# A change to a kernel

A Trainium2 kernel in Tile for eight cores. Each change is traced through the code before it is run; then its result is given, and at the end why.

## The inputs

From the reference program:

~~~python
D_MODEL = 2048
BATCH = 1
SEQ = 256
DEPTH = 1
HEAD_DIM = 128
N_HEAD_SLOTS = 8
DILATED_GROUPS = ((128, 1), (512, 4), (2048, 16))
N_GROUPS = len(DILATED_GROUPS)
ATTN_WIDTH = N_HEAD_SLOTS * HEAD_DIM
POOL_WINDOWS = (2, 4, 8, 16)
N_POOL_GROUPS = len(POOL_WINDOWS)
POOL_WIDTH = D_MODEL // 2
POOL_GROUP = POOL_WIDTH // N_POOL_GROUPS
N_BRANCHES = 2
SPLIT_SIZES = (N_GROUPS * ATTN_WIDTH,
               N_GROUPS * ATTN_WIDTH,
               N_GROUPS * ATTN_WIDTH,
               ATTN_WIDTH,
               POOL_WIDTH,
               POOL_WIDTH,
               N_BRANCHES * D_MODEL)
IN_WIDTH = sum(SPLIT_SIZES)
DEEPNORM_ALPHA = (2.0 * DEPTH) ** 0.25
DEEPNORM_BETA = (8.0 * DEPTH) ** -0.25
LN_EPS = 1e-5
NEG_INF = -1e30
kernel_name = "hybrid_dilated_attn_pool_gated_deepnorm"
_drawn_inputs = setup_float32
def setup_float32(seed: int = 0) -> dict:
    key = jax.random.key(0)
    ks = jax.random.split(key, 11)
    f32 = jnp.float32
    x = jax.random.normal(ks[0], (BATCH, SEQ, D_MODEL), f32)
    w_in = jax.random.normal(ks[1], (DEPTH, D_MODEL, IN_WIDTH), f32) * D_MODEL ** -0.5
    b_gate = jax.random.normal(ks[2], (DEPTH, N_BRANCHES * D_MODEL), f32) * 0.02
    w_pool = jax.random.normal(ks[3], (DEPTH, N_POOL_GROUPS, POOL_GROUP, POOL_GROUP), f32) * POOL_GROUP ** -0.5
    pool_scale = 1.0 + 0.02 * jax.random.normal(ks[4], (DEPTH, POOL_WIDTH), f32)
    w_proj_attn = jax.random.normal(ks[5], (DEPTH, ATTN_WIDTH, D_MODEL), f32) * ATTN_WIDTH ** -0.5 * DEEPNORM_BETA
    w_proj_pool = jax.random.normal(ks[6], (DEPTH, POOL_WIDTH, D_MODEL), f32) * POOL_WIDTH ** -0.5 * DEEPNORM_BETA
    w_out = jax.random.normal(ks[7], (DEPTH, D_MODEL, D_MODEL), f32) * D_MODEL ** -0.5 * DEEPNORM_BETA
    ln_gamma = 1.0 + 0.02 * jax.random.normal(ks[8], (DEPTH, D_MODEL), f32)
    ln_beta = 0.02 * jax.random.normal(ks[9], (DEPTH, D_MODEL), f32)
    return {"x": x, "w_in": w_in, "b_gate": b_gate, "w_pool": w_pool, "pool_scale": pool_scale,
            "w_proj_attn": w_proj_attn, "w_proj_pool": w_proj_pool, "w_out": w_out,
            "ln_gamma": ln_gamma, "ln_beta": ln_beta}
def setup_float32(seed=0):
    import zlib
    import numpy as np
    out = dict(_drawn_inputs(seed))
    spreads = {}
    factors = {'b_gate': 8.0,
     'pool_scale': 8.0,
     'w_proj_attn': 3.109,
     'ln_gamma': 2.862,
     'ln_beta': 2.783}
    for name, (base, spread) in spreads.items():
        noise = np.random.default_rng([zlib.crc32(name.encode()), seed]).standard_normal(out[name].shape)
        drawn = base * np.exp(spread * noise) if base else spread * noise
        out[name] = __import__('jax').numpy.asarray(drawn.astype(out[name].dtype))
    for name, factor in factors.items():
        out[name] = (out[name] * factor).astype(out[name].dtype)
    return out
def setup_inputs():
    return {k: jnp.asarray(v).astype(jnp.bfloat16) for k, v in setup_float32(0).items()}
~~~

## The kernel

This version passes the check below.

~~~python
import concourse.bass as bass
import concourse.tile as tile
from concourse import mybir
from concourse.libnrt import (
    TRN2_NUM_CORES_PER_NODE as NODE,
    PhysicalAddress,
    get_dma_mask_from_physical,
    logical_to_physical_core_id,
)
F32 = mybir.dt.float32
BF16 = mybir.dt.bfloat16
I32 = mybir.dt.int32
ACTF = mybir.ActivationFunctionType
ALU = mybir.AluOpType
AX = mybir.AxisListType
ET = mybir.EngineType
ALPHA = 2.0 ** 0.25
EPS = 1e-5
SCALE = 128.0 ** -0.5
ALLC = ("core_a", "core_b", "hbm")
def input_shard_spec():
    return {
        "w_pool": (None, ("core_a", "core_b"), None, "hbm"),
        "pool_scale": (None, ALLC),
        "w_proj_attn": (None, None, ALLC),
        "w_proj_pool": (None, None, ALLC),
        "w_out": (None, None, ALLC),
        "ln_gamma": (None, ALLC),
        "ln_beta": (None, ALLC),
    }
def kernel(tc, ins, outs):
    nc = tc.nc
    x, w_in, out = ins["x"], ins["w_in"], outs[0]
    wcol = w_in[0].rearrange("(k p) (n c) -> p k n c", p=128, c=256)
    with (
        tc.sbuf_pool(name="sb", bufs=1) as sb,
        tc.sbuf_pool(name="wp", bufs=4) as wp,
        tc.psum_pool(name="ps", bufs=1) as ps,
        tc.manual_schedule(engines={ET.PE, ET.SP, ET.Activation, ET.Pool, ET.DVE}),
    ):
        def S(shape, dt, name):
            return sb.tile(shape, dt, name=name)
        def P(shape, dt, tag, name):
            return ps.tile(shape, dt, name=name, tag=tag)
        mm = nc.tensor.matmul
        x_sb = [S([128, 2, 256], BF16, f"x{i}") for i in range(2)]
        xT = [S([128, 2, 256], BF16, f"xT{i}") for i in range(2)]
        xq = S([128, 128], BF16, "xq")
        xTq = S([128, 128], BF16, "xTq")
        every_q = S([128, 8, 128], BF16, "every_q")
        xo = S([128, 256], BF16, "xo")
        xTo = S([128, 256], BF16, "xTo")
        xTh = S([128, 256], BF16, "xTh")
        every_x = S([128, 8, 2, 128], BF16, "every_x")
        xres = S([128, 2, 256], BF16, "xres")
        wpool = S([128, 2, 128], BF16, "wpool")
        gam = S([128, 256], BF16, "gam")
        bet = S([128, 256], BF16, "bet")
        prm = S([128, 5], BF16, "prm")
        cmf = S([128, 2, 4, 256], BF16, "cmf")
        va = S([128, 2, 2, 128], BF16, "va")
        vb = S([128, 2, 128], BF16, "vb")
        uo = S([128, 2, 128], BF16, "uo")
        pks = S([128, 2, 256], BF16, "pks")
        every_ya = S([128, 8, 256], BF16, "every_ya")
        every_yp = S([128, 8, 256], BF16, "every_yp")
        every_m = [[S([128, 8, 128], BF16, f"every_m{j}{t}") for t in range(2)] for j in range(2)]
        every_st = [S([128, 8, 6], F32, f"every_st{t}") for t in range(2)]
        every_o = [[S([128, 2, 256], BF16, f"every_o{t}{d}") for d in range(4)] for t in range(2)]
        shared = [every_q, every_x, cmf, va, vb, uo, pks, every_ya, every_yp, *every_m[0], *every_m[1], *every_st, *every_o[0], *every_o[1]]
        ident = S([128, 128], BF16, "ident")
        ones = S([128, 512], BF16, "ones")
        nc.gpsimd.memset(ones[:], 1.0)
        nc.gpsimd.affine_select(ident[:], ones[:, 0:128], [[-1, 128]], ALU.is_equal, 0.0, base=0, channel_multiplier=1)
        def ld_x(eng, i):
            eng.dma_start(out=x_sb[i][:], in_=x[0, :, i * 256:(i + 1) * 256].rearrange("(t p) c -> p t c", p=128))
        def arms(engines):
            for arm in tc.SwitchCoreId(engines, n=4 * NODE):
                phys = [logical_to_physical_core_id(lg, arm.node_id_4 & 1, trn_type="TRN2") for lg in range(NODE)]
                lg = phys.index(arm.pa.phys)
                yield arm, phys, lg, lg % 8
        wdma = nc.sync.dma_start
        w0 = [wp.tile([128, 4, 2, 256] if i == 2 else [128, 2, 4, 256], BF16, name=("cm0", "cm1", "tm0", "cm2")[i], tag="w") for i in range(4)]
        ld_x(nc.sync, 0)
        for arm, phys, lg, rank in arms([ET.SP]):
            p_, h_ = divmod(rank, 2)
            c0, cz = h_ * 12 + p_, h_ * 8 + 36 + p_
            def static_cm(i, w):
                for kk in range(2):
                    wdma(out=w[:, kk, 0:3, :], in_=wcol[:, 2 * i + kk, c0:c0 + 9:4, :])
                wdma(out=w[:, :, 3, :], in_=wcol[:, 2 * i:2 * i + 2, cz, :])
            w = w0[0]
            wdma(out=w[:, 0, 0:3, :], in_=wcol[:, 0, c0:c0 + 9:4, :])
            wdma(out=w[:, :, 3, :], in_=wcol[:, 0:2, cz, :])
            ld_x(nc.sync, 1)
            wdma(out=xq[:], in_=x[0, h_ * 128:h_ * 128 + 128, 512 + p_ * 128:640 + p_ * 128])
            wdma(out=w[:, 1, 0:3, :], in_=wcol[:, 1, c0:c0 + 9:4, :])
            static_cm(1, w0[1])
            wdma(out=xo[:], in_=x[0, h_ * 128:h_ * 128 + 128, 1024 + p_ * 256:1280 + p_ * 256])
            t0_, dt_ = h_ * 8 + 24 + p_, h_ * 4 + 4
            for kk in range(4):
                wdma(out=w0[2][:, kk], in_=wcol[:, kk, t0_:t0_ + dt_ + 1:dt_, :])
            static_cm(2, w0[3])
        pid = nc.sync.partition_id()
        pair = pid // 2
        hb = pid % 2
        wt = dict(zip((("cm", 0), ("cm", 1), ("tm", 0), ("cm", 2)), w0))
        def ld_cm(i):
            w = wt["cm", i] = wp.tile([128, 2, 4, 256], BF16, name=f"cm{i}", tag="w")
            for kk in range(2):
                wdma(out=w[:, kk, 0:3, :], in_=wcol[:, 2 * i + kk, bass.ds(hb * 12 + pair, 3, step=4), :])
                if kk == 0:
                    wdma(out=w[:, :, 3, :], in_=wcol[:, 2 * i:2 * i + 2, bass.ds(hb * 8 + 36 + pair, 1), :].rearrange("p k n c -> p k (n c)"))
        def ld_tm(i):
            w = wt["tm", i] = wp.tile([128, 4, 2, 256], BF16, name=f"tm{i}", tag="w")
            wdma(out=w[:, :, 0, :], in_=wcol[:, 4 * i:4 * i + 4, bass.ds(hb * 8 + 24 + pair, 1), :].rearrange("p k n c -> p k (n c)"))
            wdma(out=w[:, :, 1, :], in_=wcol[:, 4 * i:4 * i + 4, bass.ds(hb * 12 + 28 + pair, 1), :].rearrange("p k n c -> p k (n c)"))
        def ld_g(i):
            w = wt["g", i] = wp.tile([128, 4, 2, 256], BF16, name=f"g{i}", tag="w")
            return [
                wdma(out=w[:, :, b, :], in_=wcol[:, 4 * i:4 * i + 4, bass.ds(pid + 48 + 8 * b, 1), :].rearrange("p k n c -> p k (n c)"))
                for b in range(2)]
        def ld_p(i):
            w = wt["p", i] = S([128, 8, 256], BF16, "p1") if i == 1 else wp.tile([128, 8, 256], BF16, name=f"p{i}", tag="w")
            src = (ins["w_proj_attn"][0], ins["w_proj_pool"][0], ins["w_out"][0, 0:1024], ins["w_out"][0, 1024:2048])[i]
            v = src.rearrange("(r p) d -> p r d", p=128)
            n = 4 if i < 2 else 2
            return [wdma(out=w[:, h:h + n, :], in_=v[:, h:h + n, :]) for h in range(0, 8, n)]
        def ld_small(i):
            if i == 0:
                for a in range(2):
                    wdma(out=wpool[:, a], in_=ins["w_pool"][0, 0, a * 128:(a + 1) * 128])
                for b in range(2):
                    wdma(out=prm[:, 2 * b:2 * b + 2],
                         in_=ins["b_gate"][0, b * 2048:(b + 1) * 2048].rearrange("(h j c) -> c h j", h=8, c=128)[:, bass.ds(pid, 1), :].rearrange("c h j -> c (h j)"))
                wdma(out=prm[:, 4:5], in_=ins["pool_scale"][0].rearrange("(c a) -> c a", a=1))
            elif i == 1:
                wdma(out=xres[:], in_=x[0].rearrange("(t p) (h c) -> p t h c", p=128, h=8)[:, :, bass.ds(pid, 1), :].rearrange("p t h c -> p t (h c)"))
            else:
                return [wdma(out=gam[:], in_=ins["ln_gamma"][0].partition_broadcast(128)),
                        wdma(out=bet[:], in_=ins["ln_beta"][0].partition_broadcast(128))]
        loads = [(ld_cm, i) for i in range(3, 8)] + [(ld_tm, i) for i in range(1, 4)] + [
            (ld_g, 0), (ld_g, 1), (ld_small, 0), (ld_g, 2), (ld_g, 3), (ld_p, 0), (ld_p, 1), (ld_p, 2), (ld_small, 1), (ld_p, 3)]
        def after(dmas, insts):
            for d in dmas:
                for i in insts:
                    tc.add_manual_dep(d.ins, i.ins.name, mybir.DependencyInfo(mybir.DependencyClass.Sync, mybir.DependencyReason.DATA),
                                      reason="keep the DMA queues free for an exchange")
        def load_next():
            nxt = loads.pop(0)
            dmas = nxt[0](*nxt[1:])
            if loads and loads[0][0] is ld_small:
                load_next()
            return dmas
        vpid = nc.vector.partition_id()
        Di = S([128, 256], I32, "Di")
        nc.gpsimd.iota(Di[:], [[-1, 256]], base=128, channel_multiplier=1)
        obi = S([128, 256], I32, "obi")
        nc.gpsimd.iota(obi[:], [[1, 256]], base=1, channel_multiplier=0)
        Bi = [S([128, 256], I32, f"Bi{b}") for b in range(2)]
        for b in range(2):
            nc.gpsimd.iota(Bi[b][:], [[1, 256]], base=-128 * b, channel_multiplier=-1)
        epst = S([128, 1], F32, "epst")
        nc.gpsimd.memset(epst[:], 4 * EPS)
        w4 = S([128, 4], F32, "w4")
        for g, w in enumerate((2, 4, 8, 16)):
            nc.gpsimd.memset(w4[:, g:g + 1], float(w))
        Df = S([128, 256], F32, "Df")
        mask = S([128, 3, 256], F32, "mask")
        ge = S([128, 256], F32, "ge")
        tmpi = S([128, 256], I32, "tmpi")
        tmpf = S([128, 256], F32, "tmpf")
        wv = S([128, 1], F32, "wv")
        rc = S([128, 256], F32, "rc")
        band = [S([128, 256], BF16, f"band{b}") for b in range(2)]
        Bf = S([128, 256], F32, "Bf")
        b1 = S([128, 256], F32, "b1")
        def const_a():
            nc.vector.tensor_copy(Df[:], Di[:])
            nc.vector.tensor_scalar(ge[:], Df[:], 0.0, None, ALU.is_ge)
            nc.vector.tensor_scalar(tmpf[:], Df[:], 128.0, None, ALU.is_le)
            nc.vector.tensor_tensor(mask[:, 0, :], ge[:], tmpf[:], ALU.mult)
        def const_b(g):
            nc.vector.tensor_scalar(tmpi[:], Di[:], (0, 3, 15)[g], None, ALU.bitwise_and)
            nc.vector.tensor_copy(tmpf[:], tmpi[:])
            nc.vector.scalar_tensor_tensor(mask[:, g, :], tmpf[:], 0.0, ge[:], ALU.is_equal, ALU.mult)
        def const_c():
            nc.vector.tensor_scalar(mask[:], mask[:], 1e30, -1e30, ALU.mult, ALU.add)
            nc.vector.tensor_copy(wv[:], w4[:, bass.ds(vpid // 2, 1)])
            nc.vector.tensor_copy(rc[:], obi[:])
            nc.vector.tensor_scalar(rc[:], rc[:], wv[:], None, ALU.min)
            nc.vector.reciprocal(rc[:], rc[:])
        def const_d(b):
            nc.vector.tensor_copy(Bf[:], Bi[b][:])
            nc.vector.tensor_scalar(b1[:], Bf[:], wv[:], None, ALU.is_lt)
            nc.vector.scalar_tensor_tensor(b1[:], Bf[:], 0.0, b1[:], ALU.is_ge, ALU.mult)
            nc.vector.tensor_tensor(b1[:], b1[:], rc[:], ALU.mult)
            nc.vector.scalar_tensor_tensor(band[b][:], Bf[:], 0.0, b1[:], ALU.is_equal, ALU.subtract)
        consts = [const_a, lambda: const_b(1), lambda: const_b(2), const_c, lambda: const_d(0), lambda: const_d(1)]
        with tc.collective(replica_groups=[list(range(8))], shared_outs=[t[:] for t in shared], sems=10) as cc:
            done = cc.sems[9]
            sent, sources = [], []
            def bcast(dst, src, k):
                inc = cc.remote_dma_broadcast_einops(dst, src, remote_sem=cc.sems[k], repeat="R p f -> S p R f", local_sem=done)
                sent.append(nc.gpsimd.remote_dma_broadcast_local_sem_inc)
                sources.append(src)
                cc.wait_inc(cc.sems[k], inc, acquire=[dst])
            def pair_exchange(k, plan, acquire):
                for arm in tc.SwitchCoreId([ET.Pool], n=4 * NODE):
                    phys = [logical_to_physical_core_id(lg, arm.node_id_4 & 1, trn_type="TRN2") for lg in range(NODE)]
                    lg = phys.index(arm.pa.phys)
                    moves = plan(lg % 2)
                    trs, used = [], 0
                    for to_mate, n, src, dst in moves:
                        pd = phys[lg ^ 1] if to_mate else phys[lg]
                        engines = ((1 << n) - 1) << used
                        used += n
                        assert get_dma_mask_from_physical(arm.pa.phys, pd) & engines == engines
                        pa = PhysicalAddress.from_phys(pd)
                        trs.append(bass.RemoteDMATransfer(
                            dma_engine_mask=engines, srcs=[src],
                            dsts=[bass.Dst(dst, rid=pa.rid, pnc=pa.pnc, write_sem=cc.sems[k].sem)],
                            alu_op=bass.HOSTGEN_ALU_COPY))
                    cc.remote_dma_fused(trs, local_sem=done)
                sent.append(16)
                sources.extend(src for _, _, src, _ in moves)
                cc.wait_inc(cc.sems[k], 16, acquire=acquire)
            px1 = P([128, 256], BF16, "b3", "px1k")
            pcm = [P([128, 2, 256], F32, f"b{s}", f"pcm{s}") for s in range(4)]
            po2 = [P([128, 256], F32, f"b{6 + t}", f"pout{t}") for t in range(2)]
            def xpose(i):
                px = P([128, 2, 256], BF16, "b5", f"px{i}")
                for kk in range(2):
                    for t in range(2):
                        nc.tensor.transpose(px[:, kk, t * 128:(t + 1) * 128], x_sb[i][:, t, kk * 128:(kk + 1) * 128], ident[:])
                nc.vector.tensor_copy(xT[i][:], px[:])
            px0 = [P([128, 128], BF16, f"b{4 + t}", f"px0{t}") for t in range(2)]
            def xpose0(kk, t, dst):
                nc.tensor.transpose(dst, x_sb[0][:, t, kk * 128:(kk + 1) * 128], ident[:])
            def xTk(k):
                if k < 4:
                    return xT[k // 2][:, k % 2, :]
                if k < 8:
                    return every_q[:, 2 * (k - 4):2 * (k - 4) + 2, :].rearrange("p a b -> p (a b)")
                p, kk = divmod(k - 8, 2)
                return every_x[:, 2 * p:2 * p + 2, kk, :]
            def xTt(k, t):
                return every_x[:, k // 2 * 2 - 8 + t, k % 2, :] if k >= 8 else xTk(k)[:, t * 128:(t + 1) * 128]
            def qshare():
                pxq = P([128, 128], BF16, "b4", "pxq")
                nc.tensor.transpose(pxq[:], xq[:], ident[:])
                nc.scalar.copy(xTq[:], pxq[:])
                bcast(every_q[:], xTq[:], 0)
            def xshare():
                pxo = P([128, 256], BF16, "b4", "pxo")
                for kk in range(2):
                    nc.tensor.transpose(pxo[:, kk * 128:(kk + 1) * 128], xo[:, kk * 128:(kk + 1) * 128], ident[:])
                nc.vector.tensor_copy(xTh[:], pxo[:])
            def xsend(mm_op):
                after([nc.vector.tensor_copy(xTo[:], xTh[:])], [mm_op])
                bcast(every_x[:].rearrange("p r k t -> p r (k t)"), xTo[:], 1)
            def run_consts(n):
                for _ in range(min(n, len(consts))):
                    consts.pop(0)()
            def warm(t, stop):
                mm(po2[t][:], ones[:, 0:128], ones[:, 0:256], start=True, stop=stop)
            for i in range(8):
                warm(i % 2, i < 6)
            nc.scalar.preload_act_table(ACTF.Exp)
            for t in range(2):
                xpose0(0, t, px0[t][:])
                (nc.scalar.copy if t else nc.vector.tensor_copy)(xT[0][:, 0, t * 128:(t + 1) * 128], px0[t][:])
            for t in range(2):
                xpose0(1, t, px1[:, t * 128:(t + 1) * 128])
            nc.vector.tensor_copy(xT[0][:, 1, :], px1[:])
            ptm = [P([128, 2, 2, 128], F32, f"b{4 + t}", f"ptm{t}") for t in range(2)]
            def tm_mm(i, ks=range(4)):
                for kk in ks:
                    k = 4 * i + kk
                    for t in range(2):
                        op = mm(ptm[t][:].rearrange("p a b c -> p (a b c)"), xTt(k, t),
                           wt["tm", i][:, kk].rearrange("p a b -> p (a b)"), start=(k == 0), stop=(k == 15))
                return op
            for i in range(8):
                for kk in range(2):
                    if i == 0 and kk == 1:
                        qshare()
                        xpose(1)
                    if i == 1 and kk == 1:
                        xshare()
                    if i == 0 and kk == 0:
                        for t in range(2):
                            for s in range(4):
                                for h in range(2):
                                    mm(pcm[s][:, h, t * 128:(t + 1) * 128], w0[0][:, 0, s, h * 128:(h + 1) * 128], xT[0][:, 0, t * 128:(t + 1) * 128],
                                       start=(t == 0 and h == 0), stop=False)
                        continue
                    for s in range(4):
                        for h in range(2):
                            mm(pcm[s][:, h, :], wt["cm", i][:, kk, s, h * 128:(h + 1) * 128], xTk(2 * i + kk),
                               start=False, stop=(i == 7 and kk == 1 and h == 1))
                run_consts(1)
                if i < 7:
                    load_next()
                if i == 1:
                    xsend(tm_mm(0))
                    load_next()
            cms = S([128, 2, 4, 256], BF16, "cms")
            after(load_next(), [(nc.vector.tensor_copy if s % 2 == 0 else nc.scalar.copy)(cms[:, :, s, :], pcm[s][:]) for s in range(4)])
            pair_exchange(2, lambda h: [
                (True, 8, cms[:, 1 - h].rearrange("p a b -> p (a b)"), cmf[:, h].rearrange("p a b -> p (a b)")),
                (False, 8, cms[:, h].rearrange("p a b -> p (a b)"), cmf[:, h].rearrange("p a b -> p (a b)")),
            ], [cmf[:]])
            tm_mm(1)
            load_next()
            tm_mm(2, range(0, 2))
            s0 = P([128, 3, 128], F32, "b2", "s0")
            for g in range(3):
                mm(s0[:, g, :], cmf[:, 0, g, 0:128], cmf[:, 1, g, 0:128], start=(g == 0), stop=(g == 2))
            s1a = P([128, 2, 256], F32, "b3", "s1a")
            s1b = P([128, 256], F32, "b1", "s1b")
            for g in range(3):
                mm(s1a[:, g, :] if g < 2 else s1b[:], cmf[:, 0, g, 128:256], cmf[:, 1, g, :], start=(g != 1), stop=(g != 0))
            tm_mm(2, range(2, 4))
            load_next()
            tm_mm(3)
            sm1 = S([128, 3, 256], F32, "sm1")
            sm0 = S([128, 3, 128], F32, "sm0")
            mx = S([128, 2], F32, "mx")
            e0 = S([128, 3, 128], BF16, "e0")
            e1 = S([128, 3, 256], BF16, "e1")
            den = S([128, 2], F32, "den")
            rden = S([128, 2], F32, "rden")
            nc.vector.scalar_tensor_tensor(sm0[:], s0[:], SCALE, mask[:, :, 128:256], ALU.mult, ALU.add)
            nc.vector.tensor_reduce(mx[:, 0:1], sm0[:], AX.XY, ALU.max, negate=True)
            nc.scalar.activation(e0[:], sm0[:], ACTF.Exp, bias=mx[:, 0:1], accum_out=den[:, 0:1])
            nc.vector.scalar_tensor_tensor(sm1[:, 0:2, :], s1a[:], SCALE, mask[:, 0:2, :], ALU.mult, ALU.add)
            nc.vector.scalar_tensor_tensor(sm1[:, 2, :], s1b[:], SCALE, mask[:, 2, :], ALU.mult, ALU.add)
            nc.vector.tensor_reduce(mx[:, 1:2], sm1[:], AX.XY, ALU.max, negate=True)
            nc.scalar.activation(e1[:], sm1[:], ACTF.Exp, bias=mx[:, 1:2], accum_out=den[:, 1:2])
            nc.vector.reciprocal(rden[:, 0:1], den[:, 0:1])
            nc.vector.tensor_scalar(e0[:], e0[:], rden[:, 0:1], None, ALU.mult)
            tms = [S([128, 2, 2, 128], BF16, f"tms{i}") for i in range(2)]
            tms_copies = [(nc.vector.tensor_copy if t == 0 else nc.scalar.copy)(tms[i][:, :, t, :], ptm[t][:, i]) for i in range(2) for t in range(2)]
            after(load_next()[1:], tms_copies[2:])
            def flat(ap):
                return ap.rearrange("p a b -> p (a b)")
            def plan_tm(h):
                moves = []
                for m in (True, False):
                    for i, dst in enumerate((va[:, 1], uo[:]) if h else (va[:, 0], vb[:])):
                        moves.append((m, 4, flat(tms[i][:, 1 - h if m else h]), flat(dst)))
                return moves
            pair_exchange(3, plan_tm, [va[:], vb[:], uo[:]])
            nc.vector.reciprocal(rden[:, 1:2], den[:, 1:2])
            nc.vector.tensor_scalar(e1[:], e1[:], rden[:, 1:2], None, ALU.mult)
            tz = S([128, 2, 256], F32, "tz")
            nc.scalar.activation(tz[:], cmf[:, :, 3, :], ACTF.Tanh, scale=0.5)
            sz = S([128, 2, 256], F32, "sz")
            nc.vector.scalar_tensor_tensor(sz[:], tz[:], 1.0, cmf[:, :, 3, :], ALU.add, ALU.mult)
            pg = [P([128, 2, 256], F32, f"b{j}", f"pg{j}") for j in range(2)]
            last_load = []
            def gate_mm(ks):
                for k in ks:
                    if k in (4, 10, 12):
                        last_load[:] = load_next()
                    for j in range(2):
                        for b in range(2):
                            mm(pg[j][:, b, :], wt["g", k // 4][:, k % 4, b, j * 128:(j + 1) * 128], xTk(k),
                               start=(k == 0 and b == 0), stop=(k == 15 and b == 1))
            gate_mm(range(0, 4))
            pt0 = P([128, 3, 256], BF16, "b2", "pt0")
            pt1 = P([128, 3, 128], BF16, "b3", "pt1")
            for g in range(3):
                nc.tensor.transpose(pt0[:, g, 0:128], e0[:, g, :], ident[:])
            for g in range(3):
                nc.tensor.transpose(pt0[:, g, 128:256], e1[:, g, 0:128], ident[:])
                nc.tensor.transpose(pt1[:, g, :], e1[:, g, 128:256], ident[:])
            at0 = S([128, 3, 256], BF16, "at0")
            at1 = S([128, 3, 128], BF16, "at1")
            nc.vector.tensor_copy(at0[:], pt0[:])
            nc.scalar.copy(at1[:], pt1[:])
            hprm = S([128, 5], F32, "hprm")
            nc.vector.tensor_scalar(hprm[:], prm[:], 0.5, None, ALU.mult)
            gate_mm(range(4, 6))
            pp = P([128, 256], F32, "b4", "pp")
            mm(pp[:, 0:128], uo[:, 0, :], band[0][:, 0:128], start=True, stop=False)
            mm(pp[:, 128:256], uo[:, 1, :], band[1][:, 128:256], start=False, stop=False)
            mm(pp[:, 128:144], uo[:, 0, :], band[0][:, 128:144], start=False, stop=True)
            pk = S([128, 256], BF16, "pk")
            pk_op = nc.scalar.mul(pk[:], pp[:], -1.0)
            pair_exchange(8, lambda h: [(m, 8, pk[:], pks[:, h]) for m in (True, False)], [pks[:]])
            after(load_next(), [pk_op])
            po = P([128, 256], F32, "b5", "po")
            vs = (va[:, 0], vb[:], va[:, 1])
            for g in range(3):
                mm(po[:], vs[g][:, 0, :], at0[:, g, :], start=(g == 0), stop=False)
            for g in range(3):
                mm(po[:, 128:256], vs[g][:, 1, :], at1[:, g, :], start=False, stop=(g == 2))
            ya = S([128, 256], BF16, "ya")
            nc.vector.scalar_tensor_tensor(ya[:], po[:], 0.5, sz[:, 0, :], ALU.mult, ALU.mult)
            bcast(every_ya[:], ya[:], 4)
            gate_mm(range(6, 10))
            py = P([128, 256], F32, "b2", "py")
            for a in range(2):
                mm(py[:], wpool[:, a, :], pks[:, a, :], start=(a == 0), stop=(a == 1))
            yp = S([128, 256], BF16, "yp")
            yp_op = nc.vector.scalar_tensor_tensor(yp[:], py[:], hprm[:, 4:5], sz[:, 1, :], ALU.mult, ALU.mult)
            bcast(every_yp[:], yp[:], 5)
            gate_mm(range(10, 12))
            after(last_load, [yp_op])
            gate_mm(range(12, 16))
            assert not loads
            tg = [S([128, 2, 256], F32, f"tg{j}") for j in range(2)]
            for j in range(2):
                for b in range(2):
                    nc.scalar.activation(tg[j][:, b, :], pg[j][:, b, :], ACTF.Tanh, bias=hprm[:, 2 * b + j:2 * b + j + 1], scale=0.5)
            nc.scalar.preload_act_table(ACTF.Abs_reciprocal_sqrt)
            pa = [[P([128, 128], F32, (("b5", "b4"), ("b0", "b5"))[t][j], f"pa{j}{t}") for t in range(2)] for j in range(2)]
            pb = [[P([128, 128], F32, (("b3", "b2"), ("b1", "b3"))[t][j], f"pb{j}{t}") for t in range(2)] for j in range(2)]
            ma = [[S([128, 128], F32, f"ma{j}{t}") for t in range(2)] for j in range(2)]
            mb = [[S([128, 128], F32, f"mb{j}{t}") for t in range(2)] for j in range(2)]
            mg = [[S([128, 128], BF16, f"mg{j}{t}") for t in range(2)] for j in range(2)]
            for t in range(2):
                nc.scalar.mul(po2[t][:], xres[:, t, :], 2 * ALPHA)
            for t in range(2):
                tk = slice(t * 128, (t + 1) * 128)
                for j in range(2):
                    for r in range(8):
                        mm(pa[j][t][:], wt["p", 0][:, r, j * 128:(j + 1) * 128], every_ya[:, r, tk], start=(r == 0), stop=(r == 7))
                    nc.vector.scalar_tensor_tensor(ma[j][t][:], tg[j][:, 0, tk], 1.0, pa[j][t][:], ALU.add, ALU.mult)
                    for r in range(8):
                        mm(pb[j][t][:], wt["p", 1][:, r, j * 128:(j + 1) * 128], every_yp[:, r, tk], start=(r == 0), stop=(r == 7))
                    nc.vector.scalar_tensor_tensor(mb[j][t][:], tg[j][:, 1, tk], 1.0, pb[j][t][:], ALU.add, ALU.mult)
                    mg_op = nc.vector.tensor_tensor(mg[j][t][:], mb[j][t][:], ma[j][t][:], ALU.add)
                    if t == j == 0:
                        after(last_load[2:], [mg_op])
                    bcast(every_m[j][t][:], mg[j][t][:], (0, 1, 6, 7)[2 * t + j])
            after(ld_small(2), [mg_op])
            y = [S([128, 256], F32, f"y{t}") for t in range(2)]
            st6 = [S([128, 6], F32, f"st6{t}") for t in range(2)]
            mv = [S([128, 2], F32, f"mv{t}") for t in range(2)]
            rs = [S([128, 1], F32, f"rs{t}") for t in range(2)]
            yb = [S([128, 256], BF16, f"yb{t}") for t in range(2)]
            for t in range(2):
                for j in range(2):
                    for r in range(8):
                        row = 2 * r + j
                        mm(po2[t][:], every_m[j][t][:, r, :], wt["p", 2 + row // 8][:, row % 8, :],
                           start=False, stop=(j == 1 and r == 7))
            seen = [S([128, 1], F32, f"seen{t}") for t in range(2)]
            def stats(t):
                nc.vector.bn_stats(st6[t][:], po2[t][:])
                bcast(every_st[t][:], st6[t][:], 4 + 4 * t)
            def see_stats(t):
                nc.vector.tensor_copy(seen[t][:], st6[t][:, 0:1])
            def aggr(t):
                nc.vector.bn_aggr(mv[t][:], every_st[t][:].rearrange("p a b -> p (a b)"))
                nc.scalar.activation(rs[t][:], mv[t][:, 1:2], ACTF.Abs_reciprocal_sqrt, bias=epst[:])
            def center(t):
                nc.vector.scalar_tensor_tensor(y[t][:], po2[t][:], mv[t][:, 0:1], gam[:], ALU.subtract, ALU.mult)
            def see_rs(t):
                nc.vector.tensor_copy(seen[t][:], rs[t][:])
            def finish(t, cols=slice(0, 256)):
                dst = every_o[t][0][:, 0, cols] if rank == 0 else yb[t][:, cols]
                nc.vector.scalar_tensor_tensor(dst, y[t][:, cols], rs[t][:], bet[:, cols], ALU.mult, ALU.add)
            pieces = ((slice(0, 112), slice(112, 256)), (slice(0, 64), slice(64, 256)))
            for arm, phys, lg, rank in arms([ET.Pool, ET.DVE, ET.Activation]):
                pd = phys[lg - rank]
                d, r = divmod(rank, 2)
                pa_ = PhysicalAddress.from_phys(pd)
                def send(t, cols=slice(0, 256)):
                    if rank == 0:
                        return
                    cc.remote_dma_fused([bass.RemoteDMATransfer(
                        dma_engine_mask=get_dma_mask_from_physical(arm.pa.phys, pd), srcs=[yb[t][:, cols]],
                        dsts=[bass.Dst(every_o[t][d][:, r, cols], rid=pa_.rid, pnc=pa_.pnc, write_sem=cc.sems[4 * t + d].sem)],
                        alu_op=bass.HOSTGEN_ALU_COPY)], local_sem=done)
                    mine.append(bin(get_dma_mask_from_physical(arm.pa.phys, pd)).count("1"))
                    mine_from.append(yb[t][:, cols])
                n_sent, n_sources, mine, mine_from = len(sent), len(sources), [], []
                stats(0)
                see_stats(0)
                aggr(0)
                center(0)
                see_rs(0)
                finish(0, pieces[0][0])
                send(0, pieces[0][0])
                stats(1)
                finish(0, pieces[0][1])
                send(0, pieces[0][1])
                see_stats(1)
                aggr(1)
                center(1)
                see_rs(1)
                for cols in pieces[1]:
                    finish(1, cols)
                    send(1, cols)
                cc.wait_inc(done, sum(sent) + sum(mine), acquire_for_writing=sources + mine_from, block_collective=True)
                del sent[n_sent:], sources[n_sources:]
                if rank == 0:
                    for t in range(2):
                        for dd in range(4):
                            total = sum(bin(get_dma_mask_from_physical(phys[lg + 2 * dd + i], pd)).count("1") for i in range(2) if dd or i)
                            cc.wait_inc(cc.sems[4 * t + dd], 2 * total, acquire=[every_o[t][dd][:]])
            for arm in tc.SwitchCoreId([ET.SP, ET.Pool], n=4 * NODE):
                phys = [logical_to_physical_core_id(lg, arm.node_id_4 & 1, trn_type="TRN2") for lg in range(NODE)]
                if phys.index(arm.pa.phys) % 8 == 0:
                    for t in range(2):
                        for d in (0, 2, 1, 3):
                            (nc.gpsimd if d == 1 else nc.sync).dma_start(
                                out=out[0, t * 128:(t + 1) * 128, d * 512:(d + 1) * 512],
                                in_=every_o[t][d][:].rearrange("p a b -> p (a b)"))
~~~

## The check

Each version is built for the chip and then run in the instruction-level simulator with its race detector on. The run must end, and the outputs must be finite and agree with the reference within bounds. A version can fail by a data race, a semaphore race, a deadlock, NaN or inf, wrong values, a read of memory that it has not written, or a refusal by the build. The simulator fills memory that was never written with NaN and refuses most reads of bytes that still belong to an earlier tile. Tile gives a tile its slot at its first write; tiles of one tag take their slots in the order in which the code first writes them, while other ready work may be reordered; a deadlock over slots is found when the kernel is built. The race detector takes semaphore waits and drains, with what follows from them, as order. Queue order serves between TensorE's matmuls and transposes, except in the row-tile case below; on another engine it does not order a compute instruction's write after an earlier compute instruction's read, whatever the distance. It also counts as data races, when nothing orders them, two engines on one PSUM bank and 32-partition quadrant, reads included; two matmuls from different row tiles of one tiling mode into one bank and quadrant; and two Pool instructions in which different Q7 cores both read or both write the same 16 partitions, the cores being counted from each operand's start partition. A wait on an engine's compute instruction covers its earlier compute instructions. Most reads of SBUF or PSUM bytes last written under another tensor's name are refused, padding included.

## Change 1, to the kernel above

~~~diff
--- before.py
+++ after.py
@@ -52,6 +52,7 @@
         xTo = S([128, 256], BF16, "xTo")
         xTh = S([128, 256], BF16, "xTh")
         every_x = S([128, 8, 2, 128], BF16, "every_x")
+        xTp = S([128, 8, 2, 128], BF16, "xTp")
         xres = S([128, 2, 256], BF16, "xres")
         wpool = S([128, 2, 128], BF16, "wpool")
         gam = S([128, 256], BF16, "gam")
@@ -97,9 +98,9 @@
             wdma(out=w[:, 1, 0:3, :], in_=wcol[:, 1, c0:c0 + 9:4, :])
             static_cm(1, w0[1])
             wdma(out=xo[:], in_=x[0, h_ * 128:h_ * 128 + 128, 1024 + p_ * 256:1280 + p_ * 256])
-            t0_, dt_ = h_ * 8 + 24 + p_, h_ * 4 + 4
-            for kk in range(4):
-                wdma(out=w0[2][:, kk], in_=wcol[:, kk, t0_:t0_ + dt_ + 1:dt_, :])
+            for kk in (0, 2):
+                for b, n in enumerate((h_ * 4 + 28 + p_, h_ * 16 + 24 + p_)):
+                    wdma(out=w0[2][:, kk:kk + 2, b, :], in_=wcol[:, kk:kk + 2, n, :])
             static_cm(2, w0[3])
         pid = nc.sync.partition_id()
         pair = pid // 2
@@ -113,8 +114,8 @@
                     wdma(out=w[:, :, 3, :], in_=wcol[:, 2 * i:2 * i + 2, bass.ds(hb * 8 + 36 + pair, 1), :].rearrange("p k n c -> p k (n c)"))
         def ld_tm(i):
             w = wt["tm", i] = wp.tile([128, 4, 2, 256], BF16, name=f"tm{i}", tag="w")
-            wdma(out=w[:, :, 0, :], in_=wcol[:, 4 * i:4 * i + 4, bass.ds(hb * 8 + 24 + pair, 1), :].rearrange("p k n c -> p k (n c)"))
-            wdma(out=w[:, :, 1, :], in_=wcol[:, 4 * i:4 * i + 4, bass.ds(hb * 12 + 28 + pair, 1), :].rearrange("p k n c -> p k (n c)"))
+            wdma(out=w[:, :, 0, :], in_=wcol[:, 4 * i:4 * i + 4, bass.ds(hb * 4 + 28 + pair, 1), :].rearrange("p k n c -> p k (n c)"))
+            wdma(out=w[:, :, 1, :], in_=wcol[:, 4 * i:4 * i + 4, bass.ds(hb * 16 + 24 + pair, 1), :].rearrange("p k n c -> p k (n c)"))
         def ld_g(i):
             w = wt["g", i] = wp.tile([128, 4, 2, 256], BF16, name=f"g{i}", tag="w")
             return [
@@ -153,8 +154,11 @@
                 load_next()
             return dmas
         vpid = nc.vector.partition_id()
-        Di = S([128, 256], I32, "Di")
-        nc.gpsimd.iota(Di[:], [[-1, 256]], base=128, channel_multiplier=1)
+        Di = [S([128, 256], I32, f"Di{b}") for b in range(2)]
+        for b in range(2):
+            nc.gpsimd.iota(Di[b][:], [[-1, 256]], base=b, channel_multiplier=2)
+        Ei = S([128, 128], I32, "Ei")
+        nc.gpsimd.iota(Ei[:], [[-1, 128]], base=0, channel_multiplier=1)
         obi = S([128, 256], I32, "obi")
         nc.gpsimd.iota(obi[:], [[1, 256]], base=1, channel_multiplier=0)
         Bi = [S([128, 256], I32, f"Bi{b}") for b in range(2)]
@@ -166,25 +170,28 @@
         for g, w in enumerate((2, 4, 8, 16)):
             nc.gpsimd.memset(w4[:, g:g + 1], float(w))
         Df = S([128, 256], F32, "Df")
-        mask = S([128, 3, 256], F32, "mask")
+        mask = S([128, 2, 512], F32, "mask")
         ge = S([128, 256], F32, "ge")
-        tmpi = S([128, 256], I32, "tmpi")
+        tmpi = S([128, 128], I32, "tmpi")
         tmpf = S([128, 256], F32, "tmpf")
         wv = S([128, 1], F32, "wv")
         rc = S([128, 256], F32, "rc")
         band = [S([128, 256], BF16, f"band{b}") for b in range(2)]
         Bf = S([128, 256], F32, "Bf")
         b1 = S([128, 256], F32, "b1")
-        def const_a():
-            nc.vector.tensor_copy(Df[:], Di[:])
-            nc.vector.tensor_scalar(ge[:], Df[:], 0.0, None, ALU.is_ge)
+        def const_a(b):
+            nc.vector.tensor_copy(Df[:], Di[b][:])
             nc.vector.tensor_scalar(tmpf[:], Df[:], 128.0, None, ALU.is_le)
-            nc.vector.tensor_tensor(mask[:, 0, :], ge[:], tmpf[:], ALU.mult)
-        def const_b(g):
-            nc.vector.tensor_scalar(tmpi[:], Di[:], (0, 3, 15)[g], None, ALU.bitwise_and)
-            nc.vector.tensor_copy(tmpf[:], tmpi[:])
-            nc.vector.scalar_tensor_tensor(mask[:, g, :], tmpf[:], 0.0, ge[:], ALU.is_equal, ALU.mult)
+            nc.vector.scalar_tensor_tensor(mask[:, b, 0:256], Df[:], 0.0, tmpf[:], ALU.is_ge, ALU.mult)
+        def const_b():
+            nc.vector.tensor_copy(Df[:, 0:128], Ei[:])
+            nc.vector.tensor_scalar(ge[:, 0:128], Df[:, 0:128], 0.0, None, ALU.is_ge)
+            for g in (1, 2):
+                nc.vector.tensor_scalar(tmpi[:], Ei[:], (0, 1, 7)[g], None, ALU.bitwise_and)
+                nc.vector.tensor_copy(tmpf[:, 0:128], tmpi[:])
+                nc.vector.scalar_tensor_tensor(mask[:, 0, 128 + g * 128:256 + g * 128], tmpf[:, 0:128], 0.0, ge[:, 0:128], ALU.is_equal, ALU.mult)
         def const_c():
+            nc.vector.tensor_copy(mask[:, 1, 256:512], mask[:, 0, 256:512])
             nc.vector.tensor_scalar(mask[:], mask[:], 1e30, -1e30, ALU.mult, ALU.add)
             nc.vector.tensor_copy(wv[:], w4[:, bass.ds(vpid // 2, 1)])
             nc.vector.tensor_copy(rc[:], obi[:])
@@ -196,7 +203,7 @@
             nc.vector.scalar_tensor_tensor(b1[:], Bf[:], 0.0, b1[:], ALU.is_ge, ALU.mult)
             nc.vector.tensor_tensor(b1[:], b1[:], rc[:], ALU.mult)
             nc.vector.scalar_tensor_tensor(band[b][:], Bf[:], 0.0, b1[:], ALU.is_equal, ALU.subtract)
-        consts = [const_a, lambda: const_b(1), lambda: const_b(2), const_c, lambda: const_d(0), lambda: const_d(1)]
+        consts = [lambda: const_a(0), lambda: const_a(1), const_b, const_c, lambda: const_d(0), lambda: const_d(1)]
         with tc.collective(replica_groups=[list(range(8))], shared_outs=[t[:] for t in shared], sems=10) as cc:
             done = cc.sems[9]
             sent, sources = [], []
@@ -246,6 +253,12 @@
                 return every_x[:, 2 * p:2 * p + 2, kk, :]
             def xTt(k, t):
                 return every_x[:, k // 2 * 2 - 8 + t, k % 2, :] if k >= 8 else xTk(k)[:, t * 128:(t + 1) * 128]
+            def xTpar(k, par):
+                if k < 4:
+                    return xT[k // 2][:, k % 2, par::2]
+                if k < 8:
+                    return xTk(k)[:, par::2]
+                return xTp[:, k - 8, par, :]
             def qshare():
                 pxq = P([128, 128], BF16, "b4", "pxq")
                 nc.tensor.transpose(pxq[:], xq[:], ident[:])
@@ -278,8 +291,9 @@
                 for kk in ks:
                     k = 4 * i + kk
                     for t in range(2):
-                        op = mm(ptm[t][:].rearrange("p a b c -> p (a b c)"), xTt(k, t),
-                           wt["tm", i][:, kk].rearrange("p a b -> p (a b)"), start=(k == 0), stop=(k == 15))
+                        for b, xt in enumerate((xTpar(k, t), xTt(k, t))):
+                            op = mm(ptm[t][:, b].rearrange("p a b -> p (a b)"), xt, wt["tm", i][:, kk, b],
+                                    start=(k == 0 and b == 0), stop=(k == 15 and b == 1))
                 return op
             for i in range(8):
                 for kk in range(2):
@@ -300,13 +314,20 @@
                             mm(pcm[s][:, h, :], wt["cm", i][:, kk, s, h * 128:(h + 1) * 128], xTk(2 * i + kk),
                                start=False, stop=(i == 7 and kk == 1 and h == 1))
                 run_consts(1)
+                if i >= 4:
+                    for k in (2 * i, 2 * i + 1):
+                        nc.scalar.copy(xTp[:, k - 8].rearrange("p b (h i) -> p b h i", h=2), xTk(k).rearrange("p h (i b) -> p b h i", b=2))
                 if i < 7:
                     load_next()
                 if i == 1:
                     xsend(tm_mm(0))
                     load_next()
             cms = S([128, 2, 4, 256], BF16, "cms")
-            after(load_next(), [(nc.vector.tensor_copy if s % 2 == 0 else nc.scalar.copy)(cms[:, :, s, :], pcm[s][:]) for s in range(4)])
+            def by_parity(ap):
+                return ap.rearrange("p a (i b) -> p a b i", b=2)
+            after(load_next(), [(nc.vector.tensor_copy if s % 2 == 0 else nc.scalar.copy)(
+                cms[:, :, s, :].rearrange("p a (b i) -> p a b i", b=2) if s in (1, 2) else cms[:, :, s, :],
+                by_parity(pcm[s][:]) if s in (1, 2) else pcm[s][:]) for s in range(4)])
             pair_exchange(2, lambda h: [
                 (True, 8, cms[:, 1 - h].rearrange("p a b -> p (a b)"), cmf[:, h].rearrange("p a b -> p (a b)")),
                 (False, 8, cms[:, h].rearrange("p a b -> p (a b)"), cmf[:, h].rearrange("p a b -> p (a b)")),
@@ -314,32 +335,30 @@
             tm_mm(1)
             load_next()
             tm_mm(2, range(0, 2))
-            s0 = P([128, 3, 128], F32, "b2", "s0")
-            for g in range(3):
-                mm(s0[:, g, :], cmf[:, 0, g, 0:128], cmf[:, 1, g, 0:128], start=(g == 0), stop=(g == 2))
-            s1a = P([128, 2, 256], F32, "b3", "s1a")
-            s1b = P([128, 256], F32, "b1", "s1b")
-            for g in range(3):
-                mm(s1a[:, g, :] if g < 2 else s1b[:], cmf[:, 0, g, 128:256], cmf[:, 1, g, :], start=(g != 1), stop=(g != 0))
+            sc = [P([128, 512], F32, f"b{2 + par}", f"sc{par}") for par in range(2)]
+            for par in range(2):
+                mm(sc[par][:, 0:256], cmf[:, 0, 0, par::2], cmf[:, 1, 0, :], start=True, stop=False)
+                for g in (1, 2):
+                    own = slice(par * 128, par * 128 + 128)
+                    mm(sc[par][:, 128 + g * 128:256 + g * 128], cmf[:, 0, g, own], cmf[:, 1, g, own], start=False, stop=(g == 2))
             tm_mm(2, range(2, 4))
             load_next()
             tm_mm(3)
-            sm1 = S([128, 3, 256], F32, "sm1")
-            sm0 = S([128, 3, 128], F32, "sm0")
+            sm = [S([128, 512], F32, f"sm{par}") for par in range(2)]
             mx = S([128, 2], F32, "mx")
-            e0 = S([128, 3, 128], BF16, "e0")
-            e1 = S([128, 3, 256], BF16, "e1")
+            e = [S([128, 512], BF16, f"e{par}") for par in range(2)]
             den = S([128, 2], F32, "den")
             rden = S([128, 2], F32, "rden")
-            nc.vector.scalar_tensor_tensor(sm0[:], s0[:], SCALE, mask[:, :, 128:256], ALU.mult, ALU.add)
-            nc.vector.tensor_reduce(mx[:, 0:1], sm0[:], AX.XY, ALU.max, negate=True)
-            nc.scalar.activation(e0[:], sm0[:], ACTF.Exp, bias=mx[:, 0:1], accum_out=den[:, 0:1])
-            nc.vector.scalar_tensor_tensor(sm1[:, 0:2, :], s1a[:], SCALE, mask[:, 0:2, :], ALU.mult, ALU.add)
-            nc.vector.scalar_tensor_tensor(sm1[:, 2, :], s1b[:], SCALE, mask[:, 2, :], ALU.mult, ALU.add)
-            nc.vector.tensor_reduce(mx[:, 1:2], sm1[:], AX.XY, ALU.max, negate=True)
-            nc.scalar.activation(e1[:], sm1[:], ACTF.Exp, bias=mx[:, 1:2], accum_out=den[:, 1:2])
-            nc.vector.reciprocal(rden[:, 0:1], den[:, 0:1])
-            nc.vector.tensor_scalar(e0[:], e0[:], rden[:, 0:1], None, ALU.mult)
+            def softmax(par):
+                nc.vector.scalar_tensor_tensor(sm[par][:], sc[par][:], SCALE, mask[:, par, :], ALU.mult, ALU.add)
+                nc.vector.tensor_reduce(mx[:, par:par + 1], sm[par][:], AX.X, ALU.max, negate=True)
+                nc.scalar.activation(e[par][:], sm[par][:], ACTF.Exp, bias=mx[:, par:par + 1], accum_out=den[:, par:par + 1])
+            def normalize(par):
+                nc.vector.reciprocal(rden[:, par:par + 1], den[:, par:par + 1])
+                nc.vector.tensor_scalar(e[par][:], e[par][:], rden[:, par:par + 1], None, ALU.mult)
+            softmax(0)
+            softmax(1)
+            normalize(0)
             tms = [S([128, 2, 2, 128], BF16, f"tms{i}") for i in range(2)]
             tms_copies = [(nc.vector.tensor_copy if t == 0 else nc.scalar.copy)(tms[i][:, :, t, :], ptm[t][:, i]) for i in range(2) for t in range(2)]
             after(load_next()[1:], tms_copies[2:])
@@ -352,8 +371,7 @@
                         moves.append((m, 4, flat(tms[i][:, 1 - h if m else h]), flat(dst)))
                 return moves
             pair_exchange(3, plan_tm, [va[:], vb[:], uo[:]])
-            nc.vector.reciprocal(rden[:, 1:2], den[:, 1:2])
-            nc.vector.tensor_scalar(e1[:], e1[:], rden[:, 1:2], None, ALU.mult)
+            normalize(1)
             tz = S([128, 2, 256], F32, "tz")
             nc.scalar.activation(tz[:], cmf[:, :, 3, :], ACTF.Tanh, scale=0.5)
             sz = S([128, 2, 256], F32, "sz")
@@ -369,17 +387,14 @@
                             mm(pg[j][:, b, :], wt["g", k // 4][:, k % 4, b, j * 128:(j + 1) * 128], xTk(k),
                                start=(k == 0 and b == 0), stop=(k == 15 and b == 1))
             gate_mm(range(0, 4))
-            pt0 = P([128, 3, 256], BF16, "b2", "pt0")
-            pt1 = P([128, 3, 128], BF16, "b3", "pt1")
-            for g in range(3):
-                nc.tensor.transpose(pt0[:, g, 0:128], e0[:, g, :], ident[:])
-            for g in range(3):
-                nc.tensor.transpose(pt0[:, g, 128:256], e1[:, g, 0:128], ident[:])
-                nc.tensor.transpose(pt1[:, g, :], e1[:, g, 128:256], ident[:])
-            at0 = S([128, 3, 256], BF16, "at0")
-            at1 = S([128, 3, 128], BF16, "at1")
-            nc.vector.tensor_copy(at0[:], pt0[:])
-            nc.scalar.copy(at1[:], pt1[:])
+            pt = [P([128, 448], BF16, f"b{2 + par}", f"pt{par}") for par in range(2)]
+            at = S([128, 2, 448], BF16, "at")
+            for par in range(2):
+                nc.tensor.transpose(pt[par][:, 0:128], e[par][:, 0:128], ident[:])
+                nc.tensor.transpose(pt[par][:, 128:192], e[par][64:128, 128:256], ident[64:128, 64:128])
+                for g in (1, 2):
+                    nc.tensor.transpose(pt[par][:, 64 + g * 128:192 + g * 128], e[par][:, 128 + g * 128:256 + g * 128], ident[:])
+                (nc.scalar.copy if par else nc.vector.tensor_copy)(at[:, par, :], pt[par][:])
             hprm = S([128, 5], F32, "hprm")
             nc.vector.tensor_scalar(hprm[:], prm[:], 0.5, None, ALU.mult)
             gate_mm(range(4, 6))
@@ -392,13 +407,17 @@
             pair_exchange(8, lambda h: [(m, 8, pk[:], pks[:, h]) for m in (True, False)], [pks[:]])
             after(load_next(), [pk_op])
             po = P([128, 256], F32, "b5", "po")
-            vs = (va[:, 0], vb[:], va[:, 1])
-            for g in range(3):
-                mm(po[:], vs[g][:, 0, :], at0[:, g, :], start=(g == 0), stop=False)
-            for g in range(3):
-                mm(po[:, 128:256], vs[g][:, 1, :], at1[:, g, :], start=False, stop=(g == 2))
+            pov = po[:].rearrange("p (b i) -> p b i", b=2)
+            mm(pov, vb[:, 0, :], at[:, :, 0:128], start=True, stop=False)
+            mm(pov[:, :, 64:128], vb[:, 1, :], at[:, :, 128:192], start=False, stop=False)
+            for g in (1, 2):
+                for par in range(2):
+                    mm(po[:, par * 128:par * 128 + 128], va[:, g - 1, par, :], at[:, par, 64 + g * 128:192 + g * 128],
+                       start=False, stop=(g == 2 and par == 1))
             ya = S([128, 256], BF16, "ya")
-            nc.vector.scalar_tensor_tensor(ya[:], po[:], 0.5, sz[:, 0, :], ALU.mult, ALU.mult)
+            def in_order(ap):
+                return ap.rearrange("p (i b) -> p b i", b=2)
+            nc.vector.scalar_tensor_tensor(in_order(ya[:]), pov, 0.5, in_order(sz[:, 0, :]), ALU.mult, ALU.mult)
             bcast(every_ya[:], ya[:], 4)
             gate_mm(range(6, 10))
             py = P([128, 256], F32, "b2", "py")
~~~

### Trace

1. The diff in order.
 - New SBUF tile `xTp` [128,8,2,128].
 - Static tm loads into `w0[2]`: four DMAs of two k rows each, with new column blocks. `ld_tm`: the same blocks through `bass.ds`.
 - `Di` becomes two iotas and `Ei` is added. `mask` becomes [128,2,512], `tmpi` [128,128]; `const_a/b/c` are rewritten.
 - `xTpar` is new; `tm_mm` does two matmuls per (k,t) into `ptm` (b4, b5).
 - For i>=4, ScalarE copies `every_x` into `xTp`.
 - `cms` copies for s=1,2 are reordered by parity.
 - `s0/s1a/s1b` (b2,b3,b1) become `sc` (b2,b3). `sm`, `e`, `softmax` and `normalize` replace the older forms.
 - `pt` (b2,b3) and `at` are new forms; one transpose has K=64.
 - `po` (b5) is in parity order, and `ya` undoes it.
 No semaphore index changes.

2. Weight columns. In 256-wide blocks, q is 0–11, k 12–23, v 24–35, z 36–39, u 40–43. New b=0 is `h*4+28+p`: 28+p (v group 1) for h=0, 32+p (v group 2) for h=1. New b=1 is `h*16+24+p`: 24+p (v group 0) and 40+p (u). The maximum is 43, inside the tensor. Static and dynamic forms agree. DMAs `kk=0,2` with b=0,1 fill all of `w0[2]`, shapes [128,2,256] on both sides. `plan_tm` sends i=0 to `va[:,h]` and i=1 to `vb` or `uo`. Hence `va[:,0]`=v1, `va[:,1]`=v2, `vb`=v0, `uo`=u.

3. Does the new `po` take them so? `vb` serves group 0 and `va[:, g - 1, par, :]` serves groups 1 and 2. They agree.

4. Token order of the rows. b=0 uses `xTpar(k,t)`: tokens t, t+2, ...; b=1 uses `xTt`, natural chunks. So v1 and v2 have parity chunks, while v0 and u stay natural. The pool matmuls on `uo` with `band` are therefore undisturbed.

5. `xTp`: who writes it before the first read? At i=4 k=8,9; at i=7 k=14,15: indices 0..7, all written. Source `every_x[:, 2p:2p+2, kk, :]` viewed "p b h i" has token h*128+2i+b, stored at parity b, index h*64+i, which is token 2*index+b. Correct. The first reader is `tm_mm(2)`, after the loop; `tm_mm(0)` and `tm_mm(1)` reach only k<8 through `xT` and `every_q`. Both views are [128,2,2,64].

6. Could ScalarE's read of `every_x` hang or meet a stale sem 1? It needs the broadcast sent at i=1, whose source comes from a VectorE copy after `tm_mm(0)`; no later ScalarE instruction precedes that chain. Sem 1 is used again for `every_m[0][1]`. A peer sends that only after this core's `ya` arrives. `ya` depends on `tm_mm(2)`, on `po`, and so on these copies. The reads are over by then.

7. `ptm` flags. Per t: `start` only at k=0,b=0. [2,2,128] fp32 is 2048 bytes, one bank. The Trainium skill's PSUM page says `first_mm` clears bits over the whole bank for the written quadrants; M=128 covers four. b=1 at k=0 then overwrites, and every later one adds. No second start cuts a sum.

8. Masks. `Di[b]` = 2p+b-j is query token minus key token. `const_a` keeps 0..128, the old condition. Group 1 needs a difference divisible by 4: in parity indices, `Ei & 1`==0. Group 2 needs 16: `Ei & 7`==0. Differences across parities are never admissible. For g=1,2 slices 256:384 and 384:512 of `mask[:,0]` are written. `const_c` copies them to row 1 before scaling. Columns 0:256 of both rows come from the two `const_a` calls. Six consts run at i=0..5. `tmpi` is still int32 for the bitwise operation. Nothing is unwritten.

9. `cms`. For s=1,2, destination "p a (b i)" and source "p a (i b)" both become [128,2,2,128], three free dimensions. ScalarE takes s=1 and VectorE s=2, from separate banks. s=0 and the z slot 3 keep natural order.

10. Scores. `sc[par]` is 512 fp32, one bank. `cmf[:, 0, 0, par::2]` gives rows 2p+par, matching `Di[par]`. Groups 1 and 2 write 256:384 and 384:512 with cleared bits, so they overwrite. b2 and b3 were `pcm2/3`, read by the `cms` copies that feed `cmf`. b1 passes from `pcm1` straight to `pg1`, whose copy is done likewise.

11. Softmax. Each row reduces 512 fp32 values over AX.X with every group in it, as a joint softmax. Diagonal entries are always allowed, so the maximum is finite and `den` is positive. Masked entries give exp of about -1e30, zero. No NaN.

12. Transposes. Offsets 0:128, 128:192, 192:320, 320:448 fill `pt`. Keys 128–255 matter only to queries 2i+par>=128, i>=64: `e[par][64:128, 128:256]`, the other rows being zero. Operands both start at partition 64, and `ident[64:128, 64:128]` is a 64x64 identity. Output is [128,64], starting at byte 256 with even count, so paired 2-byte writes land properly.

13. Is the K=64 transpose a row-tile conflict? It uses rows 64–127; its neighbours use all 128 rows, another tiling mode. The two K=64 ones share one row tile and target b2 and b3. No two row tiles of one mode meet in a bank. The bytes are disjoint, and the `at` copy waits on the bank's last transpose, which covers earlier ones. No later accumulation relies on that bank's bits before a new start.

14. `po`. `pov` is [128,2,128]; `at[:, :, 0:128]` matches at 256 columns; the 64-wide pair hits `pov[:, :, 64:128]`. Group matmuls add to each half. Only the first starts. `at` has 448 columns, all copied, by VectorE and ScalarE into disjoint rows. `in_order` writes ya at 2i+b and reads `sz` likewise; all 256 columns are covered.

15. Space. `xTp` adds 4 KiB; the rest adds about 1 KiB. Large tiles sum to roughly 100 KiB against about 208. Pool `w` allocations keep their order. The extra iotas start at partition 0, so Q7 cores keep their own partitions.

16. Weighing: no step leaves a fault open. The riskiest access is the K=64 transpose into a bank shared with full-height ones; matching operand starts at partition 64 and the single row tile in its mode close it. A pass is forecast.

Verdict before the run: it passes the check (chance of passing: 87 in 100).

### Result

The version passed the check.

## Why change 1 passed

A near version was refused by the build:

~~~text
AssertionError: matmul: the stationary operand (lhsT) lowers to [[2048, 128], [256, 2], [2, 64]], which must be a [K, M] pattern with exactly one free dimension (got 3 dims including the partition dim); slice or rearrange lhsT so its free dims merge (the compiler back end: "RHS AP can only have one free dimension")
~~~

From that version to this one:

~~~diff
--- before.py
+++ after.py
@@ -53,4 +53,5 @@
         xTh = S([128, 256], BF16, "xTh")
         every_x = S([128, 8, 2, 128], BF16, "every_x")
+        xTp = S([128, 8, 2, 128], BF16, "xTp")
         xres = S([128, 2, 256], BF16, "xres")
         wpool = S([128, 2, 128], BF16, "wpool")
@@ -257,7 +258,6 @@
                     return xT[k // 2][:, k % 2, par::2]
                 if k < 8:
-                    return every_q[:, 2 * (k - 4):2 * (k - 4) + 2, par::2]
-                p, kk = divmod(k - 8, 2)
-                return every_x[:, 2 * p:2 * p + 2, kk, par::2]
+                    return xTk(k)[:, par::2]
+                return xTp[:, k - 8, par, :]
             def qshare():
                 pxq = P([128, 128], BF16, "b4", "pxq")
@@ -315,4 +315,7 @@
                                start=False, stop=(i == 7 and kk == 1 and h == 1))
                 run_consts(1)
+                if i >= 4:
+                    for k in (2 * i, 2 * i + 1):
+                        nc.scalar.copy(xTp[:, k - 8].rearrange("p b (h i) -> p b h i", h=2), xTk(k).rearrange("p h (i b) -> p b h i", b=2))
                 if i < 7:
                     load_next()
~~~

The easiest place to break was the stationary operand. In `tm_mm`, `xt` is the second argument of `mm`, hence lhsT, and the first of each pair is `xTpar(k, t)`. The build message gives the rule: lhsT must have exactly one free dimension.

The near version sliced `every_x[:, 2 * p:2 * p + 2, kk, par::2]` directly. A row of `every_x` is 8·2·128 = 2048 elements, its rank step 256 and its token step 2, which is the refused pattern `[[2048, 128], [256, 2], [2, 64]]`. Sixty-four steps of 2 cover 128, not 256, so the two dimensions cannot merge. The near `every_q` slice has rank step 128 = 64·2 and could merge; the message's 2048 points to `every_x`.

This version first lets ScalarE regroup the data, `nc.scalar.copy(xTp[:, k - 8]...`, and reads `xTp[:, k - 8, par, :]`: 128 contiguous elements. For k from 4 to 7, `xTk(k)[:, par::2]` is one step-2 run of 128; for k below 4 it slices one row of `xT`.

The copies for i = 4 to 7 fill all eight `xTp` indices before `tm_mm(2)`, the first reader. Index h·64+i under parity b holds token h·128+2i+b, which is 2·(h·64+i)+b.

On a chip. No chip run of this version is shown, and a pass in the simulator leaves that open.

The trace in hindsight. No step states the rule that decided it. Step 5 comes nearest: it shows that `xTp` is written in full before its first read and holds the right tokens, but not that its slices give lhsT one free dimension. Steps 2 to 4, 7 and 8 support the values.

Step 6 is false in "Sem 1 is used again for `every_m[0][1]`". The index `(0,1,6,7)[2 * t + j]` gives 1 at t=0, j=1, and the destination is `every_m[j][t]`, so it is `every_m[1][0]`; `every_m[0][1]` uses semaphore 6. The order argued there still holds, since every `mg` needs `every_ya` from all eight ranks.

The run settles, for the checker, the K=64 transposes of steps 12 and 13.

To carry over. When a change gives a matmul a strided slice as its stationary operand, write out the step and count of each free dimension and check that they merge into one; here a rank step of 256 over a 64-by-2 run did not.
